# A change to a kernel

A Trainium2 kernel in raw Bass. Each change is traced through the code before it is run; then its result is given, and at the end why.

## The inputs

From the reference program:

~~~python
D_MODEL = 1024
BATCH = 1
SEQ = 1024
DEPTH = 1
DEC_BATCH = 8
DEC_SEQ = 4
PAST_LEN = 1024
PAGE_SIZE = 128
MIX_WIDTH = D_MODEL
ATTN_WIDTH = MIX_WIDTH // 2
CONV_WIDTH = MIX_WIDTH - ATTN_WIDTH
N_HEADS = 4
N_SUB = 2 * N_HEADS
HEAD_DIM = ATTN_WIDTH // N_SUB
CONV_K = 3
ROPE_THETA = 10000.0
Q_BLOCK = 128
PROJ_COLS = 3 * ATTN_WIDTH + 3 * CONV_WIDTH
N_GROUPS = 4
EXP_PER_GROUP = 8
N_EXPERTS = N_GROUPS * EXP_PER_GROUP
TOP_K_EXP = 2
D_EXPERT = D_MODEL // 4
NORM_EPS = 1e-6
SUBLN_EPS = 1e-5
kernel_name = 'hymba_diffattn_shortconv_hmoe_adaln_step'
~~~

The reference program's inputs, by name, type and shape:

~~~text
x_prompt: float32 [1, 1024, 1024]
x_sample: float32 [8, 4, 1024]
cache_k: float32 [1, 80, 128, 8, 64]
cache_v: float32 [1, 80, 128, 4, 128]
state_conv: float32 [1, 8, 2, 512]
page_table: int32 [8, 8]
c_prompt: float32 [1, 1024]
c_sample: float32 [8, 1024]
w_ada: float32 [1, 1024, 6144]
b_ada: float32 [1, 6144]
ln_mix: float32 [1, 1024]
w_in: float32 [1, 1024, 3072]
lam_q1: float32 [1, 64]
lam_k1: float32 [1, 64]
lam_q2: float32 [1, 64]
lam_k2: float32 [1, 64]
subln_g: float32 [1, 128]
w_conv: float32 [1, 3, 512]
w_out: float32 [1, 1024, 1024]
ln_ffn: float32 [1, 1024]
w_router_grp: float32 [1, 1024, 4]
b_router_grp: float32 [1, 4]
w_router_exp: float32 [1, 1024, 32]
b_router_exp: float32 [1, 32]
w_gate: float32 [1, 32, 1024, 256]
w_up: float32 [1, 32, 1024, 256]
w_down: float32 [1, 32, 256, 1024]
ln_final: float32 [1024]
~~~

## The kernel

This version passes the check below. Parts that the changes do not touch are left out, as marked.

~~~python
from contextlib import ExitStack
import concourse.bass as bass
import numpy as np
from concourse import mybir
F32 = mybir.dt.float32
I32 = mybir.dt.int32
ALU = mybir.AluOpType
ACT = mybir.ActivationFunctionType
AX_X = mybir.AxisListType.X
P = 128
D = 1024
DC = D // P
SEQ = 1024
NSEQ, LNEW = 8, 4
NSAMP = NSEQ * LNEW
NT = SEQ // P + 1
TOK = SEQ + NSAMP
AW = 512
HEADS, SUBS, HD = 4, 8, 64
PAGES = 8
# ... lines 21 to 29 left out
SCALE = HD ** -0.5
NEG = -1e30
TB = TOK // 3
# ... lines 33 to 40 left out
NCONST = _n
def constants():
    c = np.zeros((P, NCONST), np.float32)
# ... lines 44 to 46 left out
    i = np.arange(P)
    put("ident", np.eye(P, dtype=np.float32))
    put("mask", np.where(i[None, :] <= i[:, None], 0.0, NEG).astype(np.float32))
    put("upper", (i[:, None] < i[None, :]).astype(np.float32))
    put("iota", np.broadcast_to(i[None, :], (P, P)).astype(np.float32))
# ... lines 52 to 58 stand in the diff
    tok = np.arange(NT)[None, :] * P + i[:, None]
    ok = tok < TOK
    put("tokid", np.where(ok, tok, 0).astype(np.float32))
    put("valid", ok.astype(np.float32))
    r = np.arange(SUBS * LNEW)
    put("dmask", np.where(np.arange(LNEW)[None, :] <= (r % LNEW)[:, None], 0.0, NEG).astype(np.float32))
    cols = np.arange(HEADS * LNEW)
    put("pair", ((r // (2 * LNEW))[:, None] * LNEW + (r % LNEW)[:, None] == cols[None, :]).astype(np.float32))
    put("sub0", ((r // LNEW) % 2 == 0).astype(np.float32)[:, None])
# ... lines 68 to 70 left out
def build(nc, consts, x_prompt, x_sample, cache_k, cache_v, state_conv, page_table, c_prompt, c_sample,
# ... lines 72 to 93 left out
    with ExitStack() as ctx:
        K = 1024
        def at(name, off_bytes, shape, dt=F32):
            return nc.alloc_sbuf_tensor_at(name, shape, dt, offset=BASE + off_bytes)
        BASE = -(-nc.sbuf_base // 64) * 64
        psum = ctx.enter_context(nc.psum_tensor("psum", [P, 8, 512], F32))
        def sem(name):
            return ctx.enter_context(nc.semaphore(name))
        O_AB, O_X, O_W, O_H, O_VKQ, O_MA = 8 * K, 24 * K, 60 * K, 108 * K, 141 * K, 189 * K
        cst = at("cst", 0, [P, NCONST])
        small = at("small", NCONST * 4 + 32 - (NCONST * 4) % 32, [P, 224])
        kTs = at("kTs", 6 * K + 960, [P, HEADS, NSAMP])
        qTs = at("qTs", 7 * K + 448, [P, HEADS, NSAMP])
        def C(name, rows=P):
            a, b = _C[name]
            return cst[0:rows, a:b]
        ident = C("ident")
# ... lines 111 to 128 left out
        v_sb = at("v_sb", O_VKQ, [P, NT - 1, AW])
        kT = at("kT", O_VKQ + 16 * K, [P, HEADS, SEQ]); qT = at("qT", O_VKQ + 32 * K, [P, HEADS, SEQ])
        wcv = [at(f"wcv{i}", O_W + 12 * K * i, [P, DC, 3, P]) for i in range(2)]
        cg_sb = at("cg_sb", O_W + 24 * K, [P, TB]); bg_sb = at("bg_sb", O_W + 25 * K + 512, [P, TOK])
        mixC = at("mixC", O_W + 31 * K + 512, [P, 4, TOK])
        cuT = at("cuT", O_X, [P, 4, CUW])
        ctmp = at("ctmp", O_X + 17 * K, [P, TOK])
        state_sb = at("state_sb", O_X + 22 * K, [2 * NSEQ, AW]); wcvT = at("wcvT", O_X + 24 * K, [P, 4, 4])
        wconv_sb = at("wconv_sb", O_X + 25 * K, [3, AW]); ncT = at("ncT", O_X + 27 * K, [P, 4, 18])
        nc_row = at("nc_row", O_X + 28 * K, [18, AW])
        pexp = at("pexp", O_H, [P, 2, SEQ])
# ... lines 140 to 155 stand in the diff
        logit = at("logit", O_VKQ + 35 * K, [P, NT, NG + NE])
        gate_ap = at("gate_ap", O_W, [P, D]); gate_as = at("gate_as", O_W + 4 * K, [P, D])
        x1 = at("x1", O_X, [P, NT, D])
        h2row = [at(f"h2row{i}", O_H + 4 * K * i, [P, D]) for i in range(2)]
        h2T = [at(f"h2T{i}", O_H + 8 * K + 4 * K * i, [P, DC, P]) for i in range(2)]
        ojunk = at("ojunk", O_H + 16 * K, [P, D])
        otmp = at("otmp", O_H + 31 * K, [P, 512])
        rt = at("rt", O_H, [P, 3300])
        grid = at("grid", O_W + 20 * K, [1, TCOLS * NE])
# ... lines 165 to 175 left out
        th = [at(f"th{i}", O_H + 16 * K + K * i, [P, FE]) for i in range(2)]
        hid = [at(f"hid{i}", O_H + 18 * K + K * i, [P, FE]) for i in range(2)]
        hidT = [at(f"hidT{i}", O_H + 20 * K + K * i, [P, FC, P]) for i in range(2)]
        gated = [at(f"gated{i}", O_H + (22, 31)[i] * K, [P, FE]) for i in range(2)]
        yrow = [at(f"yrow{i}", O_H + 23 * K + 4 * K * i, [P, D]) for i in range(2)]
        gate_fp = at("gate_fp", O_AB, [P, D]); gate_fs = at("gate_fs", O_AB + 4 * K, [P, D])
        lnfin = at("lnfin", O_AB + 8 * K, [P, D])
        yg = [[at(f"yg{i}_{k}", O_W + 8 * K * i + 4 * K * k, [P, D]) for k in range(2)] for i in range(3)]
        fin = [at(f"fin{i}", O_W + 24 * K + 4 * K * i, [P, D]) for i in range(2)]
# ... lines 185 to 196 stand in the diff
        for name, n in (("ohs", NT * NE), ("oh1", NT * NE), ("oh2", NT * NE), ("el", NT * NE), ("ta", NT * NE), ("tb", NT * NE),
                        ("base", NT * NE), ("gm", NT), ("gs", NT * NG), ("ge", NT * NG), ("gsum", NT), ("gp", NT),
# ... lines 199 to 204 left out
        ones = at("ones", O_H + 15 * K, [P, P])
        slot_lo = at("slot_lo", O_H + 14 * K, [P, 2 * NT], I32)
        slot_hi = at("slot_hi", O_H + 14 * K + 128, [P, 2 * NT], I32)
        names = """const_in cond_in bias_in wada_in0 wada_in1 wada_in2 cond_th cond_act condT_ps condT_sb ada_ps ada_sb
# ... lines 209 to 215 stand in the diff
        gexp_in gexp_done wexp_in wexp_done oh_done cnt_ps sel_done map_ps plan_done
        wgu_in0 wgu_in1 wdn_in0 wdn_in1 idx_done xg_in0 xg_in1 xg_sched fill_out xgT_ps xgT_sb gu_ps th_done hid_done hidT_ps hidT_sb y_ps y_done y_out0 y_out1
        fin_rows_in yg_in0 yg_in1 yg_in2 comb_done ssq3_done rstd3_done fin_done fin_out0 fin_out1
        dve_step act_step pool_step m_dve_step""".split()
        S = {n: sem(n) for n in names}
        block = ctx.enter_context(nc.Block())
        def rows(t):
            return P if t < NT - 1 else NSAMP
# ... lines 224 to 226 left out
        def load_mod(eng, name, dst_p, dst_s, s):
            a = MOD[name] * D
            eng.dma_start(dst_p[:, :], mod_dram[0, a:a + D].partition_broadcast(P)).then_inc(s, 16)
            for i in range(NSEQ):
                eng.dma_start(dst_s[LNEW * i:LNEW * i + LNEW, :],
                              mod_dram[1 + i, a:a + D].partition_broadcast(LNEW)).then_inc(s, 16)
        ROWSEMS = 16 * (1 + NSEQ)
        W = S
        @block.sync
        def _(sp):
            sp.dma_start(cst[:, :], consts).then_inc(S["const_in"], 16)
            sp.dma_start(cond[0:1, :], c_prompt).then_inc(S["cond_in"], 16)
            sp.dma_start(cond[1:NSEQ + 1, :], c_sample).then_inc(S["cond_in"], 16)
            for b in range(12):
# ... lines 241 to 243 left out
                if b == 0:
                    sp.dma_start(bada[:, :], b_ada[0].partition_broadcast(NSEQ + 1)).then_inc(S["bias_in"], 16)
                    sp.dma_start(lnm[:, :], ln_mix[0].partition_broadcast(NSEQ + 1)).then_inc(S["bias_in"], 16)
                    sp.dma_start(lnf[:, :], ln_ffn[0].partition_broadcast(NSEQ + 1)).then_inc(S["bias_in"], 16)
# ... lines 248 to 251 left out
            sp.dma_start(wqkv[:, :, :], w_in_v[:, :, 0:3 * AW]).then_inc(S["wqkv_in"], 16)
# ... lines 253 to 255 left out
            for t in range(NT):
                if t >= 2:
                    sp.wait_ge(W["h_done"], t - 1)
                src = x_p[P * t:P * t + P, :] if t < NT - 1 else x_s
                sp.dma_start(xin[t % 2][0:rows(t), :], src).then_inc(S[f"x_in{t % 2}"], 16)
            sp.wait_ge(W["v_ps"], NT)
            for i in range(4):
                if i >= 2:
                    sp.wait_ge(W["cv_ps"], 3 * (i - 1))
# ... lines 265 to 274 left out
            sp.wait_ge(W["cv_ps"], 12)
# ... lines 276 to 279 left out
            for s in range(NSEQ):
                if s >= 2:
                    sp.wait_ge(W["do_ps"], s - 1)
                for g in range(2):
# ... lines 284 to 286 left out
                    for j in range(4):
# ... lines 288 to 290 left out
                        sp.dma_start(vseq[s % 2][:, p, :], vc[bass.ds(page, 1)].rearrange("o p c -> p (o c)")).then_inc(S[f"vseq_in{s % 2}"], 16)
                sp.dma_start(vnew[s % 2][:, :], vs_out[LNEW * s:LNEW * s + LNEW, :]).then_inc(S[f"vseq_in{s % 2}"], 16)
            sp.wait_ge(W["o_ps"], 32)
# ... lines 294 to 299 left out
            load_mod(sp, "scale_f", scale_p, scale_s, S["ffn_rows_in"])
            sp.wait_ge(W["kp_ps"], 64)
            load_mod(sp, "gate_a", gate_ap, gate_as, S["gate_rows_in"])
            sp.wait_ge(W["do_ps"], NSEQ)
            for t in range(NT):
                src = x_p[P * t:P * t + P, :] if t < NT - 1 else x_s
                sp.dma_start(x1[0:rows(t), t, :], src).then_inc(S["xres_in"], 16)
            sp.wait_ge(W["h2_done"], NT)
            load_mod(sp, "gate_f", gate_fp, gate_fs, S["fin_rows_in"])
            sp.dma_start(lnfin[:, :], ln_final.partition_broadcast(P)).then_inc(S["fin_rows_in"], 16)
# ... lines 310 to 329 left out
            return psum[0:rows_, b, 0:n]
# ... lines 331 to 340 stand in the diff
        def _(pe):
            mm, tr = nc.tensor.matmul, nc.tensor.transpose
# ... lines 343 to 367 left out
            def qk_transposes(t):
                n = rows(t)
                for name, src, b in (("q", qrow, 5), ("k", krow, 6)):
                    pe.wait_ge(W[f"{name}_done"], t + 1)
                    if t >= 1:
                        pe.wait_ge(W[f"{name}T_sb"], t)
# ... lines 374 to 402 left out
            for i in range(4):
                pe.wait_ge(W[f"wcv_in{i % 2}"], 48 * (i // 2 + 1))
                for tb in range(3):
# ... lines 406 to 409 left out
                    for j in (1, 2, 0):
                        for c in range(DC):
                            last = mm(psum[:, 3 * (n % 2) + j, 0:TB], wcv[i % 2][:, c, j, :], hT[:, c, TB * tb:TB * tb + TB],
                                      start=(c == 0), stop=(c == DC - 1))
                    last.then_inc(S["cv_ps"], 1)
            pe.wait_ge(W["ncT_done"], 1)
# ... lines 416 to 432 stand in the diff
                    last = tr(psum[:, 6 + i % 2, P * h:P * h + P], attrow[:, P * h:P * h + P], ident)
                last.then_inc(S["attT_ps"], 1)
            pe.wait_ge(W["cu_done"], 12)
            pe.wait_ge(W["bg_sb_s"], 12)
            pe.wait_ge(W["nc_sb"], 1)
# ... lines 438 to 464 stand in the diff
                    half = n // 4
# ... lines 466 to 468 left out
                    for c in range(4):
                        last = tr(psum[:, 4 + n % 2, P * c:P * c + P], kseq[half % 3][:, p % 4, P * c:P * c + P], ident)
                    last.then_inc(S["kp_ps"], 1)
# ... lines 472 to 504 stand in the diff
            last.then_inc(S["attsT_ps"], 1)
            pe.wait_ge(W["attsT_sb"], 1)
            def router(t):
# ... lines 508 to 511 left out
                for c in range(DC):
                    last = tr(psum[:, 4 + c // 4, P * (c % 4):P * (c % 4) + n], h2row[t % 2][0:n, P * c:P * c + P], ident[0:n, 0:n])
# ... lines 514 to 543 left out
            mm(psum[:, 1, 0:NT * NE], ones[:, :], ohs, start=True, stop=True).then_inc(S["cnt_ps"], 1)
# ... lines 545 to 587 left out
        def bc(ap, shape, axes):
            for a in axes:
                ap = ap.unsqueeze(a)
            return ap.to_broadcast(shape)
        @block.scalar
        def _(act):
            A = nc.scalar.activation
            steps = [0]
            def link(ins):
                steps[0] += 1
                ins.then_inc(S["act_step"], 1)
                act.wait_ge(S["act_step"], steps[0])
# ... lines 600 to 602 left out
            A(cth[:, :], cond[:, :], ACT.Tanh, scale=0.5).then_inc(S["cond_th"], 1)
            act.wait_ge(W["lam_done"], 1)
            A(small[:, 85:87], small[:, 87:89], ACT.Exp).then_inc(S["lam_exp"], 1)
            def squares(t):
# ... lines 607 to 610 left out
                A(junk[0:n, :], xin[t % 2][0:n, :], ACT.Square, accum_out=ssq[0:n, t:t + 1]).then_inc(S["ssq_done"], 1)
            def copy_hT(t):
                n = rows(t)
                act.wait_ge(W["hT_ps"], t + 1)
                nc.scalar.copy(hT[:, :, P * t:P * t + n], psum[:, 0:2, :].rearrange("p b (c n) -> p (b c) n", c=4)[:, :, 0:n]).then_inc(S["hT_sb"], 1)
# ... lines 616 to 618 left out
            for t in range(NT):
# ... lines 620 to 624 left out
                dst = v_sb[:, t, :] if t < NT - 1 else vs_row[0:n, :]
                nc.scalar.copy(dst, psum[0:n, 4, :]).then_inc(S["v_done"], 1)
                for u in ([t - 1] if t >= 1 else []) + ([t] if t == NT - 1 else []):
                    m = rows(u)
# ... lines 629 to 635 stand in the diff
                    act.wait_ge(W["cv_ps"], n + 1)
                    if n >= 1:
                        act.wait_ge(W["cu_done"], n)
                    nc.scalar.copy(cg_sb[:, :], psum[:, 3 * (n % 2) + 1, 0:TB]).then_inc(S["cg_sb_s"], 1)
                    if tb == 0 and i >= 1:
                        act.wait_ge(W["conv_done"], 2 * i)
                    nc.scalar.copy(bg_sb[:, TB * tb:TB * tb + TB], psum[:, 3 * (n % 2), 0:TB]).then_inc(S["bg_sb_s"], 1)
# ... lines 643 to 657 stand in the diff
                    act.wait_ge(W["att_done"], i)
                for h in range(HEADS):
                    if h or i:
                        act.wait_ge(W["ssqh_done"], 4 * i + h)
                    A(ajunk[:, 0:P], psum[:, 6 + i % 2, P * h:P * h + P], ACT.Square, scale=r1s[i % 2][:, h:h + 1],
                      accum_out=hss[:, h:h + 1]).then_inc(S["ssqh_done"], 1)
            def copy_attT(i):
# ... lines 665 to 680 stand in the diff
            head_squares(7)
            copy_attT(7)
            for s in range(NSEQ):
                for p in range(PAGES):
                    n = s * PAGES + p
                    act.wait_ge(W["kp_ps"], n + 1)
                    if n >= 2:
# ... lines 688 to 703 stand in the diff
                n = rows(t)
                act.wait_ge(W["h2T_ps"], t + 1)
                if t >= 2:
                    act.wait_ge(W["lg_ps"], t - 1)
                nc.scalar.copy(h2T[t % 2][:, :, 0:n], psum[:, 4:6, :].rearrange("p b (c n) -> p (b c) n", c=4)[:, :, 0:n]).then_inc(S["h2T_sb"], 1)
            for t in range(NT):
# ... lines 710 to 715 left out
                A(ojunk[0:n, :], x1[0:n, t, :], ACT.Square, accum_out=ss2[0:n, t:t + 1]).then_inc(S["ssq2_done"], 1)
            copy_h2T(NT - 1)
            act.wait_ge(W["gexp_in"], 1)
            A(R["ge"], R["gs"], ACT.Exp).then_inc(S["gexp_done"], 1)
            act.wait_ge(W["wexp_in"], 1)
            A(R["ee"], R["dd"], ACT.Exp).then_inc(S["wexp_done"], 1)
# ... lines 722 to 725 left out
            def copy_xgT(b):
                nc.scalar.copy(xgT[b][:, :, :], psum[:, 0:2, :].rearrange("p b (c n) -> p (b c) n", c=4)).then_inc(S["xgT_sb"], 1)
# ... lines 728 to 731 left out
            with act.Fori(0, npair) as i:
                act.sem_inc(S["fill_out"], 16)
                for b in range(2):
                    j = 2 * i + b
                    act.wait_ge(W["gu_ps"], j + 3)
                    A(th[b][:, :], psum[:, 2 + b, 0:FE], ACT.Tanh, scale=0.5).then_inc(S["th_done"], 1)
# ... lines 738 to 743 left out
            for t in range(NT):
# ... lines 745 to 748 left out
                A(fjunk[0:n, :], x1[0:n, t, :], ACT.Square, accum_out=ss2[0:n, t:t + 1]).then_inc(S["ssq3_done"], 1)
        @block.vector
        def _(dve):
            TT, TS, STT = nc.vector.tensor_tensor, nc.vector.tensor_scalar, nc.vector.scalar_tensor_tensor
            RED = nc.vector.tensor_reduce
            steps = [0]
            def link(ins):
                steps[0] += 1
                ins.then_inc(S["dve_step"], 1)
                dve.wait_ge(S["dve_step"], steps[0])
# ... lines 759 to 762 left out
            STT(cond[:, :], cth[:, :], 1.0, cond[:, :], ALU.add, ALU.mult).then_inc(S["cond_act"], 1)
# ... lines 764 to 766 left out
            RED(l4, lamv[:, 0:4:2, :], AX_X, ALU.add).then_inc(S["lam_done"], 1)
            dve.wait_ge(W["condT_ps"], 1)
            TS(condT[:, :, :], psum[:, 7, 0:DC * 9].rearrange("p (c s) -> p c s", c=DC), 0.5, None, ALU.mult).then_inc(S["condT_sb"], 1)
# ... lines 770 to 776 left out
            for b in range(12):
                dve.wait_ge(W["ada_ps"], b + 1)
                a = slice(512 * b, 512 * b + 512)
                TT(mod[:, a], psum[0:9, b % 2, :], bada[:, a], ALU.add).then_inc(S["ada_sb"], 1)
            dve.wait_ge(W["ada_sb"], 12)
            for name, ln in (("scale_a", lnm), ("scale_f", lnf)):
                a = slice(MOD[name] * D, MOD[name] * D + D)
                STT(mod[:, a], mod[:, a], 1.0, ln[:, :], ALU.add, ALU.mult).then_inc(S["ada_sb"], 1)
            def mod_row(t, which):
                return (which[0] if t < NT - 1 else which[1])[0:rows(t), :]
            def make_h(t):
# ... lines 788 to 793 left out
                TT(h, h, mod_row(t, (shift_p, shift_s)), ALU.add).then_inc(S["h_done"], 1)
            def rotate(t, name, b, row):
# ... lines 796 to 801 left out
                src = psum[0:n, b, :].rearrange("p (s u d) -> p s u d", s=SUBS, u=2)
# ... lines 803 to 808 left out
                TT(dst, dst, tmp, ALU.add).then_inc(S[f"{name}_done"], 1)
# ... lines 810 to 820 left out
            nc.vector.tensor_copy(samples[:, :, :, 0:2], psum[:, 6, 0:64].rearrange("p (c s n) -> p c s n", c=4, s=NSEQ)).then_inc(S["state_sb_s"], 1)
            nc.vector.tensor_copy(wcvT[:, :, 0:3], psum[:, 6, 64:80].rearrange("p (c k) -> p c k", c=4)[:, :, 0:3]).then_inc(S["state_sb_s"], 1)
            dve.wait_ge(W["state_sb_s"], 2)
            for i in range(4):
                for tb in range(3):
                    n = 3 * i + tb
                    dve.wait_ge(W["cg_sb_s"], n + 1)
                    src = psum[:, 3 * (n % 2) + 2, 0:TB]
# ... lines 829 to 839 left out
                for part in range(2):
# ... lines 841 to 850 left out
                    TT(dst, acc, gate, ALU.mult).then_inc(S["conv_done"], 1)
            nc.vector.tensor_copy(ncT[:, :, 0:2], cuT[:, :, SEQ:SEQ + 2])
            nc.vector.tensor_copy(ncT[:, :, 2:].rearrange("p c (s n) -> p c s n", s=NSEQ), samples[:, :, :, LNEW:]).then_inc(S["ncT_done"], 1)
            dve.wait_ge(W["conv_done"], 8)
            dve.wait_ge(W["qT_sb"], NT)
            link(nc.vector.memset(qbd[:, :, :, :], 0.0))
            for c in range(4):
                for u in range(2):
                    r = slice(64 * u, 64 * u + 64)
                    a = 8 * c + 4 * u
# ... lines 861 to 874 stand in the diff
                    dve.wait_ge(W["attT_ps"], i)
                link(TT(hsc, r1s[i % 2], hrs, ALU.mult))
# ... lines 877 to 887 stand in the diff
                link(nc.vector.reciprocal(rl[:, 0:1], l1))
                link(STT(ratio, rl[:, 0:1], l0, neglam, ALU.mult, ALU.mult))
                if w >= 1:
                    dve.wait_ge(W["adT_ps"], w)
# ... lines 892 to 925 stand in the diff
                n = rows(t)
# ... lines 927 to 931 left out
                link(STT(h, x1[0:n, t, :], rs2[0:n, t:t + 1], mod_row(t, (scale_p, scale_s)), ALU.mult, ALU.mult))
                TT(h, h, mod_row(t, (shift_p, shift_s)), ALU.add).then_inc(S["h2_done"], 1)
            def take_logits(t):
                n = rows(t)
                dve.wait_ge(W["lg_ps"], t + 1)
                TT(logit[0:n, t, :], psum[0:n, 6, 0:NG + NE], brt[0:n, :], ALU.add).then_inc(S["lg_done"], 1)
            dve.wait_ge(W["attsT_ps"], 1)
# ... lines 939 to 943 left out
            for t in range(NT):
# ... lines 945 to 947 left out
                for j in range(2):
# ... lines 949 to 953 left out
                    TT(x1[0:n, t, a], x1[0:n, t, a], otmp[0:n, :], ALU.add).then_inc(S["x1_done"], 1)
# ... lines 955 to 974 left out
            TT(r3("gs", NG), LG, bc(R["gm"], [P, NT, NG], (2,)), ALU.subtract).then_inc(S["gexp_in"], 1)
# ... lines 976 to 981 left out
            TT(R["dd"], R["m2"], R["m1"], ALU.subtract).then_inc(S["wexp_in"], 1)
            for k in ("oh1", "oh2"):
                link(TT(r3(k, NE), r3(k, NE), bc(C("valid"), [P, NT, NE], (2,)), ALU.mult))
            TT(R["ohs"], R["oh1"], R["oh2"], ALU.add).then_inc(S["oh_done"], 1)
# ... lines 986 to 1036 left out
            TS(plan[0:1, TCOLS:TCOLS + 1], plan[0:1, TCOLS + 1:TCOLS + 2], 1, None, ALU.logical_shift_right).then_inc(S["plan_done"], 1)
# ... lines 1038 to 1041 left out
            with dve.Fori(0, npair) as i:
                for b in range(2):
                    j = 2 * i + b
                    dve.wait_ge(W["th_done"], j + 1)
                    STT(gated[b][:, :], th[b][:, :], 1.0, psum[:, 2 + b, 0:FE], ALU.add, ALU.mult).then_inc(S["m_dve_step"], 1)
                    dve.wait_ge(S["m_dve_step"], j + 1)
                    STT(hid[b][:, :], gated[b][:, :], 0.5, psum[:, 2 + b, FE:2 * FE], ALU.mult, ALU.mult).then_inc(S["hid_done"], 1)
# ... lines 1049 to 1055 left out
            def finish(t):
# ... lines 1057 to 1060 left out
                STT(fin[t % 2][0:n, :], x1[0:n, t, :], rs2[0:n, t:t + 1], lnfin[0:n, :], ALU.mult, ALU.mult).then_inc(S["fin_done"], 1)
            dve.wait_ge(W["fin_rows_in"], ROWSEMS + 16)
            for t in range(NT):
# ... lines 1064 to 1069 left out
                TT(x1[0:n, t, :], x1[0:n, t, :], y0, ALU.add).then_inc(S["comb_done"], 1)
# ... lines 1071 to 1074 left out
        def _(pool):
            steps = [0]
            def link(ins):
                steps[0] += 1
                ins.then_inc(S["pool_step"], 1)
                pool.wait_ge(S["pool_step"], steps[0])
            def inverse_root(dst, src, width, eps, done):
                link(nc.gpsimd.tensor_scalar(src, src, 1.0 / width, eps, ALU.mult, ALU.add))
                n, m = src.shape
                nc.gpsimd.tensor_tensor(dst, src, C("half", n).to_broadcast([n, m]), ALU.pow).then_inc(done, 1)
# ... lines 1085 to 1092 left out
            for t in range(NT):
# ... lines 1094 to 1098 left out
                pool.dma_start(vo, v_sb[:, t, :] if t < NT - 1 else vs_row[0:n, :]).then_inc(S[f"kv_out{t % 2}"], 16)
                if t + 2 < NT:
                    root(t + 2)
# ... lines 1102 to 1108 stand in the diff
            inverse_root(hrs[0:NSAMP, :], hss[0:NSAMP, :], P, SUBLN_EPS, S["rstds_done"])
            for t in range(NT):
# ... lines 1111 to 1176 left out
~~~

## The check

Each version is built for the chip and then run in the instruction-level simulator with its race detector on. The run must end, and the outputs must be finite and agree with the reference within bounds. A version can fail by a data race, a semaphore race, a deadlock, NaN or inf, wrong values, a read of memory that it has not written, or a refusal by the build. The simulator fills memory that was never written with NaN and refuses most reads of bytes that still belong to an earlier tile.

## Change 1, to the kernel above

~~~diff
--- before.py
+++ after.py
@@ -52,7 +52,8 @@
     pos = np.zeros((NT, P), np.float32)
     pos[:NT - 1] = np.arange(SEQ).reshape(NT - 1, P)
     pos[NT - 1, :NSAMP] = PAGES * P + np.arange(NSAMP) % LNEW
-    inv = (np.float32(1.0) / (np.float32(10000.0) ** (np.arange(0, HD, 2, dtype=np.float32) / np.float32(HD)))).astype(np.float32)
+    exponent = (np.arange(0, HD, 2, dtype=np.float32) / np.float32(HD)).astype(np.float64)
+    inv = (np.float32(1.0) / (10000.0 ** exponent).astype(np.float32)).astype(np.float32)
     ang = (pos[:, :, None] * inv[None, None, :]).astype(np.float32)
     table = np.concatenate([np.cos(ang), -np.sin(ang), np.sin(ang)], axis=-1).astype(np.float32)
     put("rope", np.ascontiguousarray(table.transpose(1, 0, 2)))
@@ -140,16 +141,20 @@
         pexp2 = at("pexp2", O_H + 8 * K, [P, 2, SEQ])
         adiff = at("adiff", O_H + 16 * K, [P, SEQ])
         adT = at("adT", O_H + 20 * K, [P, SEQ // P, P])
-        attrow = at("attrow", O_H + 24 * K, [P, AW]); ajunk = at("ajunk", O_H + 26 * K, [P, AW])
+        qz = [at(f"qz{i}", O_H + 24 * K + 4 * K * i, [P, 2, HEADS, P]) for i in range(2)]
+        ajunk = at("ajunk", O_H + 32 * K, [P, P])
+        attrow = at("attrow", O_X + 34 * K, [P, AW])
         mixA = at("mixA", O_MA, [P, 4, TOK])
         kseq = [at(f"kseq{i}", O_W + 8 * K * i, [P, 4, AW]) for i in range(3)]
         vseq = [at(f"vseq{i}", O_X + 16 * K * i, [P, PAGES, AW]) for i in range(2)]
-        vnew = [at(f"vnew{i}", O_X + 32 * K + 2 * K * i, [LNEW, AW]) for i in range(2)]
+        vnew = [at("vnew0", O_W + 28 * K + 512, [LNEW, AW]), at("vnew1", O_X + 32 * K, [LNEW, AW])]
         qbd = at("qbd", O_W + 24 * K, [P, NSEQ, 4, 32])
-        kTp = [at(f"kTp{i}", O_H + 28 * K + 2 * K * i, [P, 4, P]) for i in range(2)]
-        pdec = at("pdec", O_H, [32, PAGES * P + LNEW]); snew = at("snew", O_H + 5 * K, [32, LNEW])
-        pairs = at("pairs", O_H + 6 * K, [32, 16]); aTs = at("aTs", O_H + 7 * K, [P, PAGES + 1, 16])
-        oTs = at("oTs", O_H + 8 * K, [P, HEADS, NSAMP])
+        kTp = [at(f"kTp{i}", O_H + 24 * K + 2 * K * i, [P, 4, P]) for i in range(2)]
+        pdec = [at(f"pdec{i}", O_H + 4 * K * i + 512 * i, [32, PAGES * P + LNEW]) for i in range(2)]
+        aTs = [at(f"aTs{i}", O_H + 9 * K + 5 * K * i, [P, PAGES + 1, P]) for i in range(2)]
+        snew = [at(f"snew{i}", O_H + 19 * K + 64 * i, [32, LNEW]) for i in range(2)]
+        pairs = [at(f"pairs{i}", O_H + 19 * K + 128 + 64 * i, [32, 16]) for i in range(2)]
+        orow = at("orow", O_H + 20 * K, [NSAMP, HEADS, P])
         pt_sb = at("pt_sb", O_W + 28 * K, [1, NSEQ * PAGES], I32)
         wout = at("wout", O_VKQ, [P, DC, D])
         wrt = at("wrt", O_VKQ + 32 * K, [P, DC, NG + NE]); brt = at("brt", O_VKQ + 34 * K, [P, NG + NE])
@@ -185,12 +190,12 @@
         fjunk = at("fjunk", O_W + 32 * K, [P, D])
         ssq, rstd = small[:, 0:9], small[:, 9:18]
         neglam = small[:, 18:19]
-        mx, nm, ls, rl = small[:, 20:22], small[:, 22:24], small[:, 24:28], small[:, 28:30]
+        nm, ls, rl = small[:, 20:24], small[:, 24:28], small[:, 28:30]
         ratio = small[:, 30:31]
         r1s = [small[:, 32:36], small[:, 89:93]]
         hss, hrs, hsc = small[:, 36:40], small[:, 40:44], small[:, 44:48]
         lsum = small[:, 48:52]
-        dmx, dl, dr = small[0:32, 52:56], small[0:32, 56:60], small[0:32, 60:64]
+        dmx, dl, dr = small[0:32, 52:57], small[0:32, 57:60], small[0:32, 60:64]
         sgn = small[0:32, 64:65]
         ss2, rs2 = small[:, 66:75], small[:, 75:84]
         R, off = {}, 0
@@ -209,7 +214,7 @@
         mod_out mix_rows_in lam_in lam_exp lam_done wqkv_in x_in0 x_in1 ssq_done rstd_done h_done hT_ps hT_sb q_ps k_ps v_ps
         q_done k_done v_done qT_ps kT_ps qT_sb kT_sb kv_out0 kv_out1 wcv_in0 wcv_in1 state_in state_ps state_sb_s
         cv_ps cg_sb_s bg_sb_s cu_done conv_done nc_ps nc_sb nc_out pad_done ncT_done
-        s_ps mask_done nmax_done exp_done ratio_done adiff_done adT_ps adT_sb o_ps ssqh_done rstdh_done att_done attT_ps attT_sb
+        qz_done s_ps mask_done nmax_done exp_done ratio_done adiff_done adT_ps adT_sb o_ps ssqh_done rstdh_done att_done attT_ps attT_sb
         dscore_ps page_in kseq_in0 kseq_in1 kseq_in2 vseq_in0 vseq_in1 kp_ps kp_sb qbd_done ds_ps dnew_done dmax_done dexp_done pair_done
         da_ps da_sb do_ps oT_sb oN_ps ssqs_done rstds_done atts_done attsT_ps attsT_sb
         wout_in ffn_rows_in gate_rows_in xres_in mix_ps x1_done ssq2_done rstd2_done h2_done h2_out0 h2_out1 h2T_ps h2T_sb lg_ps lg_done
@@ -331,10 +336,10 @@
         def page_scores(pe, s, p):
             n = s * PAGES + p
             pe.wait_ge(W["kp_sb"], n + 1)
-            if p == 0 and s >= 1:
-                pe.wait_ge(W["dexp_done"], 2 * s)
+            if p == 0 and s >= 2:
+                pe.wait_ge(W["dexp_done"], 2 * s - 2)
             for c in range(4):
-                last = nc.tensor.matmul(psum[0:32, p // 4, P * (p % 4):P * (p % 4) + P], qbd[:, s, c, :], kTp[n % 2][:, c, :],
+                last = nc.tensor.matmul(psum[0:32, 2 * (s % 2) + p // 4, P * (p % 4):P * (p % 4) + P], qbd[:, s, c, :], kTp[n % 2][:, c, :],
                                         start=(c == 0), stop=(c == 3))
             last.then_inc(S["dscore_ps"], 1)
         @block.tensor
@@ -416,17 +421,27 @@
             for i in range(4):
                 last = tr(psum[0:18, 7, P * i:P * i + P], ncT[:, i, :], ident)
             last.then_inc(S["nc_ps"], 1)
-            def scores(w):
+            def scores(w, u):
                 i, h = divmod(w, HEADS)
+                if w == 0 and u == 0:
+                    pe.wait_ge(W["qz_done"], 1)
+                elif h == 0 and u == 0:
+                    pe.wait_ge(W["qz_done"], i + 1)
                 if w >= 1:
-                    pe.wait_ge(W["exp_done"], 2 * w)
+                    pe.wait_ge(W["exp_done"], 2 * w + u - 1)
                 nk = P * (i + 1)
-                for s in range(2):
-                    r = slice(64 * s, 64 * s + 64)
-                    for a in range(0, nk, 512):
-                        b = min(nk, a + 512)
-                        last = mm(psum[:, 2 * s + a // 512, 0:b - a], qT[r, h, P * i:P * i + P], kT[r, h, a:b], start=True, stop=True)
+                for a in range(0, nk, 512):
+                    b = min(nk, a + 512)
+                    last = mm(psum[:, 2 * u + a // 512, 0:b - a], qz[i % 2][:, u, h, :], kT[:, h, a:b], start=True, stop=True)
                 last.then_inc(S["s_ps"], 1)
+            def weighted_values(w):
+                i, h = divmod(w, HEADS)
+                pe.wait_ge(W["adT_sb"], w + 1)
+                if h == 0 and i >= 2:
+                    pe.wait_ge(W["attT_sb"], i - 1)
+                for kt in range(i + 1):
+                    last = mm(psum[:, 6 + i % 2, P * h:P * h + P], adT[:, kt, :], v_sb[:, kt, P * h:P * h + P], start=(kt == 0), stop=(kt == i))
+                last.then_inc(S["o_ps"], 1)
             def att_transposes(i):
                 pe.wait_ge(W["att_done"], i + 1)
                 for h in range(HEADS):
@@ -438,27 +453,40 @@
             pe.wait_ge(W["state_sb_s"], 2)
             pe.wait_ge(W["v_done"], NT)
             pe.wait_ge(W["kT_sb"], NT)
-            scores(0)
+            scores(0, 0)
+            scores(0, 1)
             for w in range(8 * HEADS):
                 i, h = divmod(w, HEADS)
                 if w + 1 < 8 * HEADS:
-                    scores(w + 1)
+                    scores(w + 1, 0)
+                    scores(w + 1, 1)
+                if w >= 1:
+                    weighted_values(w - 1)
+                if h == 3 and i >= 1:
+                    att_transposes(i - 1)
                 pe.wait_ge(W["adiff_done"], w + 1)
-                if w >= 1:
-                    pe.wait_ge(W["adT_sb"], w)
                 for kt in range(i + 1):
                     last = tr(psum[:, 4 + kt // 4, P * (kt % 4):P * (kt % 4) + P], adiff[:, P * kt:P * kt + P], ident)
                 last.then_inc(S["adT_ps"], 1)
-                pe.wait_ge(W["adT_sb"], w + 1)
-                if h == 0 and i >= 2:
-                    pe.wait_ge(W["attT_sb"], i - 1)
-                for kt in range(i + 1):
-                    last = mm(psum[:, 6 + i % 2, P * h:P * h + P], adT[:, kt, :], v_sb[:, kt, P * h:P * h + P], start=(kt == 0), stop=(kt == i))
-                last.then_inc(S["o_ps"], 1)
-                if h == 2 and i >= 1:
-                    att_transposes(i - 1)
+            weighted_values(8 * HEADS - 1)
             att_transposes(7)
+            def sample_values(s):
+                pe.wait_ge(W["pair_done"], s + 1)
+                pe.wait_ge(W["dnew_done"], min(s + 2, NSEQ))
+                for p in range(PAGES + 1):
+                    m = P if p < PAGES else LNEW
+                    last = mm(psum[0:m, 7, 16 * p:16 * p + 16], pdec[s % 2][:, P * p:P * p + m], pairs[s % 2][:, :], start=True, stop=True)
+                last.then_inc(S["da_ps"], 1)
+                pe.wait_ge(W["da_sb"], s + 1)
+                pe.wait_ge(W[f"vseq_in{s % 2}"], 16 * (PAGES + 1) * (s // 2 + 1))
+                for p in range(PAGES + 1):
+                    if p < PAGES:
+                        last = mm(psum[:, 6, :], aTs[s % 2][:, p, :], vseq[s % 2][:, p, :], start=(s == 0 and p == 0), stop=False)
+                    else:
+                        last = mm(psum[:, 6, :], aTs[s % 2][0:LNEW, p, :], vnew[s % 2][:, :], start=False, stop=(s == NSEQ - 1))
+                last.then_inc(S["do_ps"], 1)
             pe.wait_ge(W["qbd_done"], 1)
+            pe.wait_ge(W["attT_sb"], 8)
             for s in range(NSEQ):
                 for p in range(PAGES):
                     n = s * PAGES + p
@@ -472,33 +500,14 @@
                     if p >= 1:
                         page_scores(pe, s, p - 1)
                 page_scores(pe, s, PAGES - 1)
+                if s >= 2:
+                    pe.wait_ge(W["da_sb"], s - 1)
+                for c in range(4):
+                    last = mm(psum[0:32, 7, 256:256 + LNEW], qbd[:, s, c, :], kTs[:, c, LNEW * s:LNEW * s + LNEW], start=(c == 0), stop=(c == 3))
+                last.then_inc(S["ds_ps"], 1)
                 if s >= 1:
-                    pe.wait_ge(W["dnew_done"], s)
-                for c in range(4):
-                    last = mm(psum[0:32, 2, 0:LNEW], qbd[:, s, c, :], kTs[:, c, LNEW * s:LNEW * s + LNEW], start=(c == 0), stop=(c == 3))
-                last.then_inc(S["ds_ps"], 1)
-                pe.wait_ge(W["pair_done"], s + 1)
-                pe.wait_ge(W["dexp_done"], 2 * s + 2)
-                if s >= 1:
-                    pe.wait_ge(W["da_sb"], s)
-                for p in range(PAGES + 1):
-                    m = P if p < PAGES else LNEW
-                    last = mm(psum[0:m, 3, 16 * p:16 * p + 16], pdec[:, P * p:P * p + m], pairs[:, :], start=True, stop=True)
-                last.then_inc(S["da_ps"], 1)
-                pe.wait_ge(W["da_sb"], s + 1)
-                pe.wait_ge(W[f"vseq_in{s % 2}"], 16 * (PAGES + 1) * (s // 2 + 1))
-                if s == 0:
-                    pe.wait_ge(W["attT_sb"], 8)
-                for h in range(HEADS):
-                    o = psum[:, 6, NSAMP * h + LNEW * s:NSAMP * h + LNEW * s + LNEW]
-                    for p in range(PAGES):
-                        mm(o, vseq[s % 2][:, p, P * h:P * h + P], aTs[:, p, LNEW * h:LNEW * h + LNEW], start=(p == 0), stop=False)
-                    last = mm(o, vnew[s % 2][:, P * h:P * h + P], aTs[0:LNEW, PAGES, LNEW * h:LNEW * h + LNEW], start=False, stop=True)
-                last.then_inc(S["do_ps"], 1)
-            pe.wait_ge(W["oT_sb"], 1)
-            for h in range(HEADS):
-                last = tr(psum[0:NSAMP, 7, P * h:P * h + P], oTs[:, h, :], ident)
-            last.then_inc(S["oN_ps"], 1)
+                    sample_values(s - 1)
+            sample_values(NSEQ - 1)
             pe.wait_ge(W["atts_done"], 1)
             for h in range(HEADS):
                 last = tr(psum[:, 5, NSAMP * h:NSAMP * h + NSAMP], attrow[0:NSAMP, P * h:P * h + P], ident[0:NSAMP, 0:NSAMP])
@@ -629,7 +638,8 @@
                     for name, dst, dst_s, b in (("q", qT, qTs, 5), ("k", kT, kTs, 6)):
                         act.wait_ge(W[f"{name}T_ps"], u + 1)
                         to = dst[:, :, P * u:P * u + P] if u < NT - 1 else dst_s[:, :, :]
-                        nc.scalar.copy(to, psum[:, b, :].rearrange("p (h n) -> p h n", h=HEADS)[:, :, 0:m]).then_inc(S[f"{name}T_sb"], 1)
+                        nc.scalar.mul(to, psum[:, b, :].rearrange("p (h n) -> p h n", h=HEADS)[:, :, 0:m],
+                                      SCALE if name == "q" else 1.0).then_inc(S[f"{name}T_sb"], 1)
             for i in range(4):
                 for tb in range(3):
                     n = 3 * i + tb
@@ -643,15 +653,14 @@
             act.wait_ge(W["nc_ps"], 1)
             nc.scalar.copy(nc_row[:, :], psum[0:18, 7, :]).then_inc(S["nc_sb"], 1)
             pe2 = [pexp, pexp2]
-            def exps(w):
+            def exps(w, u):
                 nk = P * (w // HEADS + 1)
-                act.wait_ge(W["nmax_done"], w + 1)
+                act.wait_ge(W["nmax_done"], 2 * w + u + 1)
                 if w >= 2:
                     act.wait_ge(W["adiff_done"], w - 1)
-                for s in range(2):
-                    src = psum[:, 2 * s:2 * s + 2, :].rearrange("p b n -> p (b n)")[:, 0:nk]
-                    A(pe2[w % 2][:, s, 0:nk], src, ACT.Exp, bias=nm[:, s:s + 1], scale=SCALE,
-                      accum_out=ls[:, 2 * (w % 2) + s:2 * (w % 2) + s + 1]).then_inc(S["exp_done"], 1)
+                src = psum[:, 2 * u:2 * u + 2, :].rearrange("p b n -> p (b n)")[:, 0:nk]
+                k = 2 * (w % 2) + u
+                A(pe2[w % 2][:, u, 0:nk], src, ACT.Exp, bias=nm[:, k:k + 1], accum_out=ls[:, k:k + 1]).then_inc(S["exp_done"], 1)
             def head_squares(i):
                 act.wait_ge(W["o_ps"], 4 * i + 4)
                 if i >= 1:
@@ -665,16 +674,17 @@
                 act.wait_ge(W["attT_ps"], i + 1)
                 nc.scalar.copy(mixA[:, :, P * i:P * i + P], psum[:, 6 + i % 2, :].rearrange("p (h n) -> p h n", h=HEADS)).then_inc(S["attT_sb"], 1)
             act.wait_ge(W["cv_ps"], 12)
-            exps(0)
+            exps(0, 0)
+            exps(0, 1)
             for w in range(8 * HEADS):
                 i, h = divmod(w, HEADS)
                 if w + 1 < 8 * HEADS:
-                    exps(w + 1)
+                    exps(w + 1, 0)
                 act.wait_ge(W["adT_ps"], w + 1)
-                if w >= 1:
-                    act.wait_ge(W["o_ps"], w)
                 nc.scalar.copy(adT[:, 0:i + 1, :], psum[:, 4:6, :].rearrange("p b (c n) -> p (b c) n", c=4)[:, 0:i + 1, :]).then_inc(S["adT_sb"], 1)
-                if h == 0 and i >= 1:
+                if w + 1 < 8 * HEADS:
+                    exps(w + 1, 1)
+                if h == 1 and i >= 1:
                     head_squares(i - 1)
                 if h == 3 and i >= 1:
                     copy_attT(i - 1)
@@ -688,16 +698,20 @@
                         act.wait_ge(W["dscore_ps"], n - 1)
                     nc.scalar.copy(kTp[n % 2][:, :, :], psum[:, 4 + n % 2, :].rearrange("p (c n) -> p c n", c=4)).then_inc(S["kp_sb"], 1)
                 act.wait_ge(W["dmax_done"], s + 1)
-                if s >= 1:
-                    act.wait_ge(W["da_ps"], s)
-                A(pdec[:, 0:PAGES * P], psum[0:32, 0:2, :].rearrange("p b n -> p (b n)"), ACT.Exp, bias=dmx[:, 3:4], scale=SCALE,
+                if s >= 2:
+                    act.wait_ge(W["da_ps"], s - 1)
+                b, m = s % 2, dmx[:, 3 + s % 2:4 + s % 2]
+                A(pdec[b][:, 0:PAGES * P], psum[0:32, 2 * b:2 * b + 2, :].rearrange("p b n -> p (b n)"), ACT.Exp, bias=m,
                   accum_out=dl[:, 0:1]).then_inc(S["dexp_done"], 1)
-                A(pdec[:, PAGES * P:], snew[:, :], ACT.Exp, bias=dmx[:, 3:4], scale=SCALE, accum_out=dl[:, 1:2]).then_inc(S["dexp_done"], 1)
-            act.wait_ge(W["oN_ps"], 1)
+                A(pdec[b][:, PAGES * P:], snew[b][:, :], ACT.Exp, bias=m, accum_out=dl[:, 1:2]).then_inc(S["dexp_done"], 1)
+            act.wait_ge(W["do_ps"], NSEQ)
+            for h in range(HEADS):
+                nc.scalar.copy(orow[:, h, :], psum[32 * h:32 * h + 32, 6, P * h:P * h + P]).then_inc(S["oT_sb"], 1)
+            act.wait_ge(W["oT_sb"], 4)
             for h in range(HEADS):
                 if h:
                     act.wait_ge(W["ssqs_done"], h)
-                A(ajunk[0:NSAMP, 0:P], psum[0:NSAMP, 7, P * h:P * h + P], ACT.Square, accum_out=hss[0:NSAMP, h:h + 1]).then_inc(S["ssqs_done"], 1)
+                A(ajunk[0:NSAMP, 0:P], orow[:, h, :], ACT.Square, accum_out=hss[0:NSAMP, h:h + 1]).then_inc(S["ssqs_done"], 1)
             act.wait_ge(W["attsT_ps"], 1)
             nc.scalar.copy(mixA[:, :, SEQ:TOK], psum[:, 5, 0:HEADS * NSAMP].rearrange("p (h n) -> p h n", h=HEADS)).then_inc(S["attsT_sb"], 1)
             def copy_h2T(t):
@@ -861,14 +875,14 @@
                     last = nc.vector.tensor_copy(qbd[r, :, c, a:a + LNEW], qTs[r, c, :].rearrange("p (s q) -> p s q", s=NSEQ))
             last.then_inc(S["qbd_done"], 1)
             scores = psum[:, 0:4, :].rearrange("p (s b) n -> p s (b n)", s=2)
-            def maxima(w):
+            def maxima(w, u):
                 i = w // HEADS
-                dve.wait_ge(W["s_ps"], w + 1)
-                diag = scores[:, :, P * i:P * i + P]
-                TT(diag, diag, bc(C("mask"), [P, 2, P], (1,)), ALU.add).then_inc(S["mask_done"], 1)
-                dve.wait_ge(W["mask_done"], w + 1)
-                link(RED(mx, scores[:, :, 0:P * (i + 1)], AX_X, ALU.max))
-                TS(nm, mx, -SCALE, None, ALU.mult).then_inc(S["nmax_done"], 1)
+                dve.wait_ge(W["s_ps"], 2 * w + u + 1)
+                diag = scores[:, u, P * i:P * i + P]
+                TT(diag, diag, C("mask"), ALU.add).then_inc(S["mask_done"], 1)
+                dve.wait_ge(W["mask_done"], 2 * w + u + 1)
+                k = 2 * (w % 2) + u
+                RED(nm[:, k:k + 1], scores[:, u, 0:P * (i + 1)], AX_X, ALU.max, negate=True).then_inc(S["nmax_done"], 1)
             def attention_rows(i):
                 dve.wait_ge(W["rstdh_done"], i + 1)
                 if i >= 1:
@@ -877,11 +891,12 @@
                 for h in range(HEADS):
                     last = STT(attrow[:, P * h:P * h + P], psum[:, 6 + i % 2, P * h:P * h + P], hsc[:, h:h + 1], gsub, ALU.mult, ALU.mult)
                 last.then_inc(S["att_done"], 1)
-            maxima(0)
+            maxima(0, 0)
+            maxima(0, 1)
             for w in range(8 * HEADS):
                 i, h = divmod(w, HEADS)
                 if w + 1 < 8 * HEADS:
-                    maxima(w + 1)
+                    maxima(w + 1, 0)
                 dve.wait_ge(W["exp_done"], 2 * w + 2)
                 l0, l1 = ls[:, 2 * (w % 2):2 * (w % 2) + 1], ls[:, 2 * (w % 2) + 1:2 * (w % 2) + 2]
                 nc.vector.reciprocal(r1s[i % 2][:, h:h + 1], l0)
@@ -892,34 +907,48 @@
                 nk = P * (i + 1)
                 p2 = (pexp, pexp2)[w % 2]
                 STT(adiff[:, 0:nk], p2[:, 1, 0:nk], ratio, p2[:, 0, 0:nk], ALU.mult, ALU.add).then_inc(S["adiff_done"], 1)
-                if h == 0 and i >= 1:
+                if w + 1 < 8 * HEADS:
+                    maxima(w + 1, 1)
+                if h == 1 and i >= 1:
                     attention_rows(i - 1)
             attention_rows(7)
-            for s in range(NSEQ):
+            def sample_maxima(s):
+                b = s % 2
                 dve.wait_ge(W["ds_ps"], s + 1)
-                if s >= 1:
-                    dve.wait_ge(W["dexp_done"], 2 * s)
-                TT(snew[:, :], psum[0:32, 2, 0:LNEW], C("dmask", 32), ALU.add).then_inc(S["dnew_done"], 1)
+                TT(snew[b][:, :], psum[0:32, 7, 256:256 + LNEW], C("dmask", 32), ALU.add).then_inc(S["dnew_done"], 1)
                 dve.wait_ge(W["dnew_done"], s + 1)
-                RED(dmx[:, 0:1], psum[0:32, 0:2, :].rearrange("p b n -> p (b n)"), AX_X, ALU.max)
-                link(RED(dmx[:, 1:2], snew[:, :], AX_X, ALU.max))
+                RED(dmx[:, 0:1], psum[0:32, 2 * b:2 * b + 2, :].rearrange("p b n -> p (b n)"), AX_X, ALU.max)
+                link(RED(dmx[:, 1:2], snew[b][:, :], AX_X, ALU.max))
                 link(TT(dmx[:, 2:3], dmx[:, 0:1], dmx[:, 1:2], ALU.max))
-                TS(dmx[:, 3:4], dmx[:, 2:3], -SCALE, None, ALU.mult).then_inc(S["dmax_done"], 1)
+                TS(dmx[:, 3 + b:4 + b], dmx[:, 2:3], -1.0, None, ALU.mult).then_inc(S["dmax_done"], 1)
+            def sample_weights(s):
+                b = s % 2
+                dve.wait_ge(W["da_ps"], s + 1)
+                seq = [aTs[b][:, :, :].rearrange("p n (h x) -> p n h x", h=HEADS)[:, :, :, LNEW * r:LNEW * r + LNEW] for r in (s - 2, s)] if s >= 2 else [
+                    None, aTs[b][:, :, :].rearrange("p n (h x) -> p n h x", h=HEADS)[:, :, :, LNEW * s:LNEW * s + LNEW]]
+                if s >= 2:
+                    dve.wait_ge(W["do_ps"], s - 1)
+                    nc.vector.memset(seq[0], 0.0)
+                nc.vector.tensor_copy(seq[1][:, 0:PAGES], psum[:, 7, 0:16 * PAGES].rearrange("p (n h q) -> p n h q", n=PAGES, h=HEADS))
+                nc.vector.tensor_copy(seq[1][0:LNEW, PAGES], psum[0:LNEW, 7, 16 * PAGES:16 * PAGES + 16].rearrange("p (h q) -> p h q", h=HEADS)).then_inc(S["da_sb"], 1)
+            def sample_pairs(s):
                 dve.wait_ge(W["dexp_done"], 2 * s + 2)
                 link(TT(dl[:, 2:3], dl[:, 0:1], dl[:, 1:2], ALU.add))
                 link(nc.vector.reciprocal(dr[:, 0:1], dl[:, 2:3]))
                 link(TT(dr[:, 1:2], dr[:, 0:1], sgn, ALU.mult))
-                TS(pairs[:, :], C("pair", 32), dr[:, 1:2], None, ALU.mult).then_inc(S["pair_done"], 1)
-                dve.wait_ge(W["da_ps"], s + 1)
+                TS(pairs[s % 2][:, :], C("pair", 32), dr[:, 1:2], None, ALU.mult).then_inc(S["pair_done"], 1)
+            dve.wait_ge(W["attT_ps"], 8)
+            for b in range(2):
+                link(nc.vector.memset(aTs[b][:, :, :], 0.0))
+            for s in range(NSEQ):
+                sample_maxima(s)
                 if s >= 1:
-                    dve.wait_ge(W["do_ps"], s)
-                nc.vector.tensor_copy(aTs[:, 0:PAGES, :], psum[:, 3, 0:16 * PAGES].rearrange("p (n c) -> p n c", n=PAGES))
-                nc.vector.tensor_copy(aTs[0:LNEW, PAGES, :], psum[0:LNEW, 3, 16 * PAGES:16 * PAGES + 16]).then_inc(S["da_sb"], 1)
-            dve.wait_ge(W["do_ps"], NSEQ)
-            nc.vector.tensor_copy(oTs[:, :, :], psum[:, 6, 0:HEADS * NSAMP].rearrange("p (h n) -> p h n", h=HEADS)).then_inc(S["oT_sb"], 1)
+                    sample_weights(s - 1)
+                sample_pairs(s)
+            sample_weights(NSEQ - 1)
             dve.wait_ge(W["rstds_done"], 1)
             for h in range(HEADS):
-                last = STT(attrow[0:NSAMP, P * h:P * h + P], psum[0:NSAMP, 7, P * h:P * h + P], hrs[0:NSAMP, h:h + 1],
+                last = STT(attrow[0:NSAMP, P * h:P * h + P], orow[:, h, :], hrs[0:NSAMP, h:h + 1],
                            gsub[0:NSAMP, :], ALU.mult, ALU.mult)
             last.then_inc(S["atts_done"], 1)
             def make_h2(t):
@@ -1102,7 +1131,21 @@
             pool.wait_ge(W["nc_sb"], 1)
             pool.dma_start(cp_out, nc_row[0:2, :]).then_inc(S["nc_out"], 16)
             pool.dma_start(cs_out, nc_row[2:18, :]).then_inc(S["nc_out"], 16)
+            def pad_queries(i):
+                if i >= 2:
+                    pool.wait_ge(W["s_ps"], 8 * (i - 1))
+                link(nc.gpsimd.tensor_copy(qz[i % 2][0:64, 0, :, :], qT[0:64, :, P * i:P * i + P]))
+                nc.gpsimd.tensor_copy(qz[i % 2][64:P, 1, :, :], qT[64:P, :, P * i:P * i + P]).then_inc(S["qz_done"], 1)
+                pool.wait_ge(W["qz_done"], i + 1)
+            pool.wait_ge(W["cv_ps"], 12)
+            for i in range(2):
+                link(nc.gpsimd.memset(qz[i][64:P, 0, :, :], 0.0))
+                link(nc.gpsimd.memset(qz[i][0:64, 1, :, :], 0.0))
+                pad_queries(i)
             for i in range(8):
+                if i + 1 < 8 and i >= 1:
+                    pool.wait_ge(W["rstdh_done"], i)
+                    pad_queries(i + 1)
                 pool.wait_ge(W["ssqh_done"], 4 * i + 4)
                 inverse_root(hrs, hss, P, SUBLN_EPS, S["rstdh_done"])
             pool.wait_ge(W["ssqs_done"], 4)
~~~

### Trace

1. Hunks in order.
- `inv` is computed with a float64 exponent.
- SBUF map: `qz` at O_H+24K, `ajunk` at O_H+32K, `attrow` at O_X+34K, `vnew0` at O_W+28K+512, and new `kTp`, `pdec`, `aTs`, `snew`, `pairs`, `orow`.
- `small`: `nm` is 4 wide, `mx` is gone, `dmx` is 5 wide. New semaphore `qz_done`.
- PE: page scores alternate banks 0-1 and 2-3; `scores(w, u)` is split; `weighted_values` is delayed; decode goes through banks 6 and 7.
- ACT: q is scaled on copy, `exps(w, u)` is split, `orow` copies are added.
- DVE: `maxima(w, u)`, `sample_maxima`, `sample_weights`, `sample_pairs`, and the final STT reads `orow`.
- Pool: `pad_queries`.

2. Extents in O_H (33K). `qz` is 2*4*128*4 = 4096 B each, 24K to 32K. `ajunk` takes 512 B at 32K. `pdec` is 4112 B, at 0 and 4.5K. `aTs` is 9*128*4 = 4608 B, at 9K and 14K, ending at 18.5K. `snew` and `pairs` sit at 19K, `orow` at 20K to 22K, `kTp` at 24K to 28K. None of the simultaneously live decode buffers overlap. `dmx` 52:57 and `dl` 57:60 fit, with three `dl` columns used.

3. Is `qz` written over a live `hT`, or from an unfinished `qT`? Pool waits `cv_ps` 12, the last `hT` reader. PE waited for `qT_sb` 8 before its last q transpose, so blocks 0 to 7 of `qT` are complete. The zero halves are memset through `link`, and PE waits `qz_done` 1 at w=0 and i+1 at each new block. Rewriting for i=2 waits `s_ps` 8, which is all 4*2 score groups of block 0; i=7 waits 48, blocks 0 to 5. These accesses are ordered.

4. Does the prompt pipeline cycle? `scores(1,0)` waits `exp_done` 1 and `scores(1,1)` waits 2. `maxima(1,0)` waits `s_ps` 3, and `exps(1,0)` waits `nmax_done` 3. DVE then writes `adiff`, PE transposes it, ACT copies `adT` and runs `exps(1,1)` behind `nmax_done` 4. Middle w=17 (i=4, h=1): `head_squares(3)` needs `o_ps` 16, issued by `weighted_values(15)` at PE trip 16. Pool then raises `rstdh_done` to 4, DVE rows follow, and PE transposes at w=19. Padding of block 5 needs `rstdh_done` 4 and is consumed at PE trip 19, w+1=20. At w=31 no further scores are asked for, and `weighted_values(31)` stands after the loop. No cycle appears.

5. Removed `o_ps` wait before the `adT` copy: can ACT overwrite `adT` under PE? `adT_ps` w+1 is raised after `weighted_values(w-1)` on PE, and the Trainium skill's TensorE page says matmuls complete in program order. The bank 4/5 transposes of w also follow the `adT_sb` wait inside `weighted_values(w-1)`. Closed for both.

6. Bank 7 carries `ds` at column 256 and `da` at 0 to 143. At s=1 PE has no `da_sb` wait before `ds`; can it collide with the DVE read of `ds(0)`? ACT's first `kp_sb` above 8 comes after its `dmax_done` 1 wait, hence after `dnew_done` 1, and PE waits for it. At s=2 PE waits `da_sb` 1. `sample_values(0)` waits `dnew_done` 2, so `ds(1)` has been read; the last waits min(9, 8) = 8. Closed at first, middle and last trips.

7. Decode buffers. `pdec[b]` is rewritten after `da_ps` s-1; banks 2b and 2b+1 after `dexp_done` 2s-2; `aTs[b]` after `do_ps` s-1. `pairs[b]` follows `sample_weights(s-1)`, which waited `da_ps` s. For s=3, `seq` clears columns 4 to 7 of each head and writes 12 to 15. The product into bank 6 starts once, at s=0, p=0, and stops at s=7; head h sits on partitions 32h, columns 128h. `orow` takes exactly these diagonals. The values are sound.

8. `vnew0` spans O_W+28.5K to 30.5K, where `bg_sb` (25.5K, 4224 B) ended. `pt_sb` at 28K to 28.25K is clear. The lines holding the SP waits before the first sequence are left out, so nothing is concluded there.

9. `attrow` moved to O_X+34K, 512*4 = 2 KiB, so O_X+34K to 36K. Which other names hold these bytes? `vseq` ends at 32K and `vnew1` at 34K, so both are clear. `x1 = at("x1", O_X, [P, NT, D])` is 9*1024*4 = 36K, so `x1[:, 8, :]` is O_X+32K to 36K. Its upper half, columns 512 to 1023, is `attrow`.

10. Is `attrow` dead when `x1` arrives? SP does `sp.wait_ge(W["do_ps"], NSEQ)` and then issues `sp.dma_start(x1[0:rows(t), t, :], src)` for t=0 to 8; t=8 writes partitions 0 to 31. The last prompt read of `attrow` is before that. The sample use is not: ACT waits `do_ps` NSEQ, copies `orow`, and raises `ssqs_done`; Pool raises `rstds_done`; only then does DVE run `STT(attrow[0:NSAMP, ...], orow...)`, and PE reads `attrow[0:NSAMP, ...]` for `attsT_ps`. The same 32 partitions and 2 KiB are involved.

11. Could some wait order them? SP's earlier waits are `o_ps` 32, `kp_ps` 64 and `do_ps` 8, all satisfied before the sample STT can begin. Between the `do_ps` wait and the nine x1 loads no line waits for `atts_done` or `attsT_ps`. In the other direction, DVE waits only `rstds_done` before the STT, and PE only `atts_done`; neither waits `xres_in`. The DMA write is unordered against both the STT writes and the transpose reads. The old place, O_H+24K, lay outside `x1`.

12. Weighing: the pipeline, bank 7 and `qz` close on semaphores. The `attrow`/`x1[8]` overlap exists on every schedule and involves two writers plus a PE reader. Wrong sample rows could also result, but the race detector would be expected to report the unordered accesses first. Forecast: a data race.

Verdict before the run: it fails with a data race (chance of passing: 4 in 100).

### Result

The version failed with a data race.

~~~text
RaceCondition: Single-core race (core 0)
WRITE(attrow_103) without proper synchronization with prior op WRITE(x1_131) that updates xres_in to 144, but this WRITE only waited on xres_in >= 0. The prior op is SDMA packets on HWDGE queue of SP (qSPDynamicHW) engines 0,1,2,3,4,5,6,7,8,9,10,11,12,13,14,15 (#242 on engine 0).
Prior Instruction I-1315 :  SP DMACopy out=[dt.float32@x1_131_set+8192:[[9216, 32], [1, 1024]]] in=[dt.float32@in_x_sample_dram_set:[[1024, 32], [1, 1024]]] queue=qSPDynamicHW mode=Copy oob_is_err=True cce_op=AluOpType.bypass single_packet=False ant_dge_precooked=True  update:S[xres_in]+=16
Current Instruction I-6327 : DVE TensorScalarPtr wait:S[rstds_done]>=1 out=[dt.float32@attrow_103_set:[[512, 32], [1, 128]]] in=[dt.float32@orow_123_set:[[512, 32], [1, 128]], dt.float32@small_50_set+40:[[224, 32], [1, 1]], dt.float32@small_50_set+96:[[224, 32], [1, 128]]] op0=AluOpType.mult reverse0=False op1=AluOpType.mult reverse1=False apply_transpose=False is_tensor_scalar_addr=False is_scalar_tensor_tensor=True is_tensor_tensor_scan=False negate_second_output=False 
~~~

## Trying a fix

Steps 9 to 11 found this fault. The message's prior write is the `t=8` `x1` load, the ninth increment bringing `xres_in` to 144 (9*16); the current one is the sample STT, waiting only on `rstds_done`. The load must follow PE's last `attrow` read, counted by `attsT_ps`.

~~~diff
--- before.py
+++ after.py
@@ -309,4 +309,6 @@
             for t in range(NT):
                 src = x_p[P * t:P * t + P, :] if t < NT - 1 else x_s
+                if t == NT - 1:
+                    sp.wait_ge(W["attsT_ps"], 1)
                 sp.dma_start(x1[0:rows(t), t, :], src).then_inc(S["xres_in"], 16)
             sp.wait_ge(W["h2_done"], NT)
~~~

`attsT_ps` follows PE's `attrow` reads, which follow DVE's four writes through `atts_done`, so the load of `x1[:, 8, :]` comes after both. Loads 0 to 7 end at O_X+32K and need no new wait. No printed line before `attsT_ps` needs `xres_in`, so no cycle appears. No bytes move. The remaining risk is a later race or wrong value that the first stop hid, likely only in left-out lines. Chance of passing: 88 in 100.

The patched version passed the check.

The run confirms that waiting for `attsT_ps` before the ninth load removes the race and that no later fault shows in the check; the patched version was not run on a chip. It cures the fault and keeps all of the change, but gives up the overlap of that load with the sample norm. By the printed map, a separate sample buffer at O_H+28K, over dead `qz[1]`, could serve instead, if no buffer in the left-out lines is live there; no run tested it.

## Why change 1 failed

The code's addresses and waits give the rule: where two names share bytes, the first write to those bytes under the later name must be ordered after their last use under the earlier one, across engines by a wait or a chain of waits. The Trainium skill's overview calls engines parallel and synchronized only through semaphores. Before the change `attrow` lay at O_H+24K, outside `x1`, so these lines needed no such wait.

A chip is exposed too: the load can replace attention rows before PE reads them, or DVE can overwrite the sample residual. Wrong values on a chip: not run.

The trace in hindsight. The forecast was right. Steps 9 to 11 decided it, and they hold: the run named the two writers that they had left unordered. The PE read against the load, from step 11, was not named by the message, and the patched version's wait orders it too.

Step 8 rested on left-out lines: `vnew0` at 28.5K to 30.5K overlaps `bg_sb`, which ends at 29.625K. The patched version keeps that placement, so its pass settles this doubt for the check. It does the same for the `qz` hand-off, the split prompt pipeline and the bank 7 traffic of steps 3 to 7.

To carry over. When a hand-placed buffer moves to a new offset, compare its byte range with that of every other buffer, whatever its base. Where two ranges overlap, check that the first write to the shared bytes under the later name, by a DMA or an engine, is ordered after their last use under the earlier name, including a reuse in a later phase. Loads 0 to 7 here write none of `attrow`'s bytes and need no such order against it.
